# A change to a kernel

A Trainium2 kernel in Tile. Each change is traced through the code before it is run; then its result is given, and at the end why.

## The inputs

From the reference program:

~~~python
D_MODEL = 1024
BATCH = 1
SEQ = 512
DEPTH = 2
GRID_W = 64
CTX_LEN = 256
HEAD_DIM = 64
N_HEADS_A = 8
N_KV_A = 2
N_HEADS_B = 8
N_HEADS_C = 8
N_KV_C = 2
MIX_WIDTH = HEAD_DIM * (N_HEADS_A + N_HEADS_B + N_HEADS_C)
Q_BLOCK = 128
NB_ROWS = 8
NB_COLS = 16
WINDOW = 128
ROPE_THETA = 10000.0
EPS = 1e-6
IN_SIZES = (
    N_HEADS_A * HEAD_DIM, N_KV_A * HEAD_DIM, N_KV_A * HEAD_DIM,
    N_HEADS_B * HEAD_DIM, N_HEADS_B * HEAD_DIM, N_HEADS_B * HEAD_DIM,
    N_HEADS_C * HEAD_DIM, N_KV_C * HEAD_DIM, N_KV_C * HEAD_DIM,
    MIX_WIDTH,
)
IN_WIDTH = sum(IN_SIZES)
kernel_name = "hybrid_parallel_groups_flow_backbone"
_drawn_inputs = setup_inputs
def setup_inputs(seed: int = 0) -> dict:
    key = jax.random.key(seed)
    ks = jax.random.split(key, 14)
    f32 = jnp.float32
    n_rel = (2 * NB_ROWS - 1, 2 * NB_COLS - 1)
    return {
        "x": jax.random.normal(ks[0], (BATCH, SEQ, D_MODEL), f32),
        "c": jax.random.normal(ks[1], (BATCH, D_MODEL), f32),
        "ctx": jax.random.normal(ks[2], (BATCH, CTX_LEN, D_MODEL), f32),
        "c_ctx": jax.random.normal(ks[3], (D_MODEL,), f32),
        "norm_w": 1.0 + 0.05 * jax.random.normal(ks[4], (DEPTH, D_MODEL), f32),
        "ada_w": jax.random.normal(ks[5], (DEPTH, D_MODEL, 3 * D_MODEL), f32) * D_MODEL ** -0.5,
        "ada_b": 0.02 * jax.random.normal(ks[6], (DEPTH, 3 * D_MODEL), f32),
        "w_in": jax.random.normal(ks[7], (DEPTH, D_MODEL, IN_WIDTH), f32) * D_MODEL ** -0.5,
        "w_out": jax.random.normal(ks[8], (DEPTH, MIX_WIDTH, D_MODEL), f32) * MIX_WIDTH ** -0.5,
        "q_norm_a": 1.0 + 0.05 * jax.random.normal(ks[9], (DEPTH, HEAD_DIM), f32),
        "k_norm_a": 1.0 + 0.05 * jax.random.normal(ks[10], (DEPTH, HEAD_DIM), f32),
        "rpb_b": 0.1 * jax.random.normal(ks[11], (DEPTH, N_HEADS_B) + n_rel, f32),
        "sink_c": 0.5 * jax.random.normal(ks[12], (DEPTH, N_HEADS_C), f32),
        "final_norm_w": 1.0 + 0.05 * jax.random.normal(ks[13], (D_MODEL,), f32),
    }
def setup_inputs(seed=0):
    import zlib
    import numpy as np
    out = dict(_drawn_inputs(seed))
    spreads = {}
    factors = {'norm_w': 2.723,
     'ada_b': 2.702,
     'q_norm_a': 8.0,
     'k_norm_a': 8.0,
     'rpb_b': 8.0,
     'sink_c': 64.0}
    for name, (base, spread) in spreads.items():
        noise = np.random.default_rng([zlib.crc32(name.encode()), seed]).standard_normal(out[name].shape)
        drawn = base * np.exp(spread * noise) if base else spread * noise
        out[name] = __import__('jax').numpy.asarray(drawn.astype(out[name].dtype))
    for name, factor in factors.items():
        out[name] = (out[name] * factor).astype(out[name].dtype)
    return out
~~~

## The kernel

This version passes the check below. Parts that the changes do not touch are left out, as marked.

~~~python
from contextlib import ExitStack
import numpy as np
import concourse.bacc as bacc
import concourse.bass as bass
import concourse.tile as tile
from concourse import mybir
from concourse.bass_utils import run_bass_kernel_spmd
from concourse.masks import make_identity
F32 = mybir.dt.float32
F32R = mybir.dt.float32r
AF = mybir.ActivationFunctionType
OP = mybir.AluOpType
AX = mybir.AxisListType
PSUM = bass.MemoryType.PSUM
D = 1024
KT = 8
NT = 512
NCX = 256
NA = NT + NCX
HD = 64
FT = 12
EPS = 1e-6
NEG = -1.0e30
RPB = 8 * 15 * 31
RPAD = 32
FT_ORDER = (0, 1, 2, 3, 8, 9, 10, 11, 4, 5, 6, 7)
PLAN = [[("kv", 0), ("c", 0)], [("v", 0), ("c", 1)], [("c", 2)], [("g", 0), ("c", 3)], [("b", 0)], [("b", 1)],
        [("v", 1), ("b", 2)], [("b", 3), ("g", 1)]]
KEEP = 3
RSPAN = 7 * 31 + 48
CFG = dict(hp=600, hpf=600, pj=2, T=2, O=1, P=6, qt=5, kt=3, vt=4, gt=4, wh=5, ws=3, pt=3, bm=2, tA=1, OT=1, u=1, tl=1, ab="pj", tR=1, map={}, ada=2, h0=300, h1=1000, a0=9, H=2, hr=0, cp="A", cv="A", w0="D", w1=("D", "D"), w2=(("D", "D"), ("D", "D")), hb="D", ws_="P")
WT_A_KV, WT_A, WT_BV, WT_BG = 0, 1, 5, 7
WF_BQ, WF_BK, WF_CQ, WF_CK, WF_CV, WF_CG = 0, 4, 8, 12, 13, 14
SM_C, SM_NW, SM_AB, SM_FW = 0, 16, 32, 80
SM_N = 88
BC_QN, BC_KN, BC_SINK = 0, 128, 256
BC_N = 272
EN = dict(qdk="D", q0="D", q1="P", q2="P", q3="P", cqlo="P", cklo="P", ckcp="D", cr0="P", cr1="P", cr2="P", sq="D", spl="DP", fin="P", tab="P")
def body(tc, xT, small, bcast, rpb, adaw, wt, wf, wo, trigA, trigC, mskB, mskC, outT):
    nc = tc.nc
    es = ExitStack()
    const = es.enter_context(tc.tile_pool(name="const", bufs=1))
    wpool = es.enter_context(tc.tile_pool(name="w", bufs=CFG["wh"]))
    hpool = es.enter_context(tc.tile_pool(name="h", bufs=16))
    qkv = es.enter_context(tc.tile_pool(name="qkv", bufs=1))
    dram = es.enter_context(tc.tile_pool(name="dram", bufs=1, space=bass.MemoryType.DRAM))
    ps = es.enter_context(tc.tile_pool(name="ps", bufs=1, space=PSUM))
    ident = const.tile([128, 128], F32)
    make_identity(nc, ident)
    identr = const.tile([128, 128], F32R)
    nc.vector.tensor_copy(identr, ident)
    sm = const.tile([128, SM_N], F32)
    nc.sync.dma_start(sm, small)
    bc = const.tile([128, BC_N], F32)
    nc.sync.dma_start(bc, bass.AP(tensor=bcast.tensor, offset=bcast.offset, ap=[[0, 128], [1, BC_N]]))
    ones = const.tile([128, 2], F32)
    nc.vector.memset(ones, 1.0)
    mhalf = const.tile([128, 8], F32)
    nc.vector.memset(mhalf, -0.5)
    onesw = const.tile([128, 64], F32)
    nc.vector.memset(onesw, 1.0)
    negsink = const.tile([128, 16], F32)
    nc.vector.tensor_scalar(negsink, bc[:, BC_SINK:BC_SINK + 16], -1.0, None, op0=OP.mult)
    def pj():
        return ps.tile([128, 512], F32, name="pj", bufs=CFG["pj"])
    Sbig = ps.tile([128, 1536], F32)
    def psT():
        return ps.tile([128, 512], F32, name="T", bufs=CFG["T"])
    def after(inst, name):
        tc.add_manual_dep(inst.ins, name, mybir.DependencyInfo(mybir.DependencyClass.NoSync,
                                                               mybir.DependencyReason.DATA), reason="bank")
    Obig = ps.tile([128, 512], F32)
    opv = {"half": 0}
    def psO():
        return Obig
    def half_O():
        opv["half"] ^= 1
        return Obig[:, 256 * opv["half"]:256 * opv["half"] + 256]
    silu_c = const.tile([128, KT, 2], F32)
    th_c = const.tile([128, KT, 2], F32)
    cT = sm[:, SM_C:SM_C + 16].rearrange("p (k s) -> p k s", s=2)
    nc.scalar.activation(th_c, cT, AF.Tanh, scale=0.5)
    nc.vector.scalar_tensor_tensor(silu_c, th_c, 1.0, cT, op0=OP.add, op1=OP.mult)
    nc.vector.tensor_scalar(silu_c, silu_c, 0.5, None, op0=OP.mult)
    modT = {(l, t): const.tile([128, KT, 2], F32, name=f"mod{l}_{t}") for l in range(2) for t in range(3)}
    ADA = [((0, 1, j), (0, 0, j)) for j in range(KT)] + [((0, 2, j), (0, 2, j + 1)) for j in range(0, KT, 2)]
    ADA += [((1, 1, j), (1, 0, j)) for j in range(KT)] + [((1, 2, j), (1, 2, j + 1)) for j in range(0, KT, 2)]
    def ada_load(k, pool, tag, bufs):
        sts = []
        for half in range(2):
            st = pool.tile([128, 4, 256], F32, name="ada", tag=tag, bufs=bufs)
            nc.sync.dma_start(st, adaw[k, half])
            sts.append(st)
        return sts
    def ada(k, sts, bank):
        pm = bank()
        nc.vector.memset(pm[:, 0:256], 0.0)
        for half, st in enumerate(sts):
# ... lines 99 to 101 left out
        sb = wpool.tile([128, 256], F32, name="adasb", bufs=1)
# ... lines 103 to 105 left out
        for i, (l, third, j) in enumerate(ADA[k]):
            m = modT[l, third][:, j, :]
            nc.vector.tensor_reduce(m, pm[:, 256 + i * 128:384 + i * 128].rearrange("p (g q) -> p q g", g=4)[:, 0:2, :],
                                    axis=AX.X, op=OP.add)
            if third == 1:
                nc.vector.tensor_scalar(m, m, abw[:, l, 0, j:j + 1], abw[:, l, 1, j:j + 1], op0=OP.mult, op1=OP.add)
            else:
                c = SM_AB + l * 24 + third * 8 + j
                nc.vector.tensor_scalar(m, m, sm[:, c:c + 1], None, op0=OP.add)
    abw = const.tile([128, 2, 2, KT], F32)
    for l in range(2):
        nw = sm[:, SM_NW + l * 8:SM_NW + l * 8 + 8]
        nc.vector.tensor_copy(abw[:, l, 0, :], nw)
        nc.vector.scalar_tensor_tensor(abw[:, l, 1, :], sm[:, SM_AB + l * 24 + 8:SM_AB + l * 24 + 16], 1.0, nw,
                                       op0=OP.add, op1=OP.mult)
    wlo = {"n": 0, "by": CFG["w0"]}
    def split(src, shape):
        hi = wpool.tile([128, 512], F32R, name="wh")
        lo = wpool.tile([128, 512], F32R, name="wl")
        nc.scalar.activation(hi, src, AF.Copy)
        wlo["n"] += 1
        eng = nc.vector if wlo["by"][wlo["n"] % len(wlo["by"])] == "D" else nc.gpsimd
        eng.tensor_sub(lo, src, hi.bitcast(F32))
        a, b = shape
        return hi.rearrange("p (a b) -> p a b", a=a), lo.rearrange("p (a b) -> p a b", a=a)
    def load_w1(dram_ap, i, shape):
        st = wpool.tile([128, 512], F32, name="ws", bufs=CFG["ws"])
        nc.sync.dma_start(st, dram_ap[:, i * 512:(i + 1) * 512])
        return split(st, shape)
    def load_w(dram_ap, shape):
        return [load_w1(dram_ap, i, shape) for i in range(2)]
    def load_wf(l, s):
        return load_w(wf[l, s], (4, 128))
    def load_wt(l, s):
        return load_w(wt[l, s, 0], (2, 256)) + load_w(wt[l, s, 1], (2, 256))
    hh, hl = {}, {}
    turn = {}
    def en(kind):
        turn[kind] = turn.get(kind, -1) + 1
        return nc.vector if EN[kind][turn[kind] % len(EN[kind])] == "D" else nc.gpsimd
    def cols(h, c0, n):
        return h[0][:, c0:c0 + n] if c0 < NT else h[1][:, c0 - NT:c0 - NT + n]
    def new_h():
        return (hpool.tile([128, NT], F32R, name="hL"), hpool.tile([128, NCX], F32R, name="hC"))
    def proj_f(l, s, need_ctx, bank, done):
        w = load_wf(l, s)
        for c0, n in ((0, NT), (NT, NCX)):
# ... lines 153 to 166 left out
    def proj_t(l, s, tiles, bank, done):
        banks = early.pop((l, s), None)
        w = None if banks else load_wt(l, s)
        for t2 in range(0, tiles, 2):
            p = banks.pop(0) if banks else bank()
            for t in range(0 if w is None else 2):
                i = 0
                c0 = (t2 + t) * 128
                for kt in range(KT):
                    wh, wl = w[kt // 2]
                    r = kt % 2
                    for a, b in ((hh, wh), (hh, wl), (hl, wh)):
                        nc.tensor.matmul(p[:, t * 256:(t + 1) * 256], cols(a[kt], c0, 128), b[:, r, :],
                                         start=(i == 0), stop=(i == 23))
                        i += 1
                    yield 3 * 256 / 2400
            with tc.high_priority(offset=CFG["hp"]):
                done(p[:, 0:512].rearrange("p (t c) -> p t c", t=2), t2)
    def add_sq(sums, x, kt, n, pool, bank=psO):
        sq = pool.tile([128, NT], F32, name="sq", bufs=3)
        nc.scalar.activation(sq[:, 0:n], x, AF.Square)
        if kt == 0:
            sums.append(sq)
            return
        en("sq").tensor_add(sums[0][:, 0:n], sums[0][:, 0:n], sq[:, 0:n])
        if kt == KT - 1:
            pss = bank()
            for t in range(n // 128):
                nc.tensor.matmul(pss[:, 2 * t:2 * t + 2], sums[0][:, t * 128:(t + 1) * 128], ones,
                                 start=(t == 0), stop=True, skip_group_check=True)
            sums.append(pss)
    def rstd_rows(pss, n, pool, out):
        k = n // 128
        rstd = pool.tile([128, 4], F32, name="rstd", bufs=2)
        nc.vector.tensor_scalar(rstd[:, 0:k], pss[:, 0:2 * k].rearrange("p (t s) -> p t s", s=2)[:, :, 0],
                                1.0 / D, EPS, op0=OP.mult, op1=OP.add)
        nc.gpsimd.tensor_tensor(rstd[:, 0:k], rstd[:, 0:k], mhalf[:, 0:k], op=OP.pow)
        for t in range(k):
            nc.tensor.transpose(out[:, t * 128:(t + 1) * 128], rstd[:, t:t + 1].to_broadcast([128, 128]), ident)
        return out
    xsrc = {0: [xT[kt * 128:(kt + 1) * 128, :] for kt in range(KT)]}
    SETS = ((0, NT), (NT, NA))
    with tc.tile_pool(name="p0", bufs=1, reuse_waits="tile") as p0:
        xs = {}
        rb = {}
        def load_x(s):
            c0, c1 = SETS[s]
            for kt in range(KT):
                x = p0.tile([128, c1 - c0], F32, name=f"x{s}", bufs=8)
                nc.sync.dma_start(x, xT[kt * 128:(kt + 1) * 128, c0:c1])
                xs[s, kt] = x
        def norm_x(s):
            n = SETS[s][1] - SETS[s][0]
            sums = []
            for kt in range(KT):
                add_sq(sums, xs[s, kt], kt, n, p0, lambda: Obig[:, s * 8:])
            r = p0.tile([128, n], F32, name=f"rb{s}")
            nc.scalar.activation(r, rstd_rows(sums[1], n, p0, Sbig[:, s * 512:s * 512 + n])[:, 0:n], AF.Copy)
            rb[s] = r
        def make_h(kt, s):
            A, B = [modT[0, t][:, kt, s:s + 1] for t in (1, 0)]
            n = SETS[s][1] - SETS[s][0]
            x = xs[s, kt]
            nc.vector.scalar_tensor_tensor(x, x, A, rb[s], op0=OP.mult, op1=OP.mult)
            nc.scalar.activation(hh[kt][s], x, AF.Identity, bias=B)
            if kt % 2 == s:
                nc.vector.scalar_tensor_tensor(hl[kt][s], x, B, hh[kt][s].bitcast(F32), op0=OP.add, op1=OP.subtract)
            else:
                nc.gpsimd.tensor_scalar(x, x, B, None, op0=OP.add)
                nc.gpsimd.tensor_sub(hl[kt][s], x, hh[kt][s].bitcast(F32))
        load_x(0)
        sts = {0: ada_load(0, p0, "ada", CFG["a0"])}
# ... lines 239 to 244 left out
        for kt in range(KT):
# ... lines 246 to 272 left out
    def newQ():
        return qkv.tile([128, NA], F32R, name="qt", bufs=CFG["qt"])
    def newK():
        return qkv.tile([128, 2, NA], F32R, name="kt", bufs=CFG["kt"])
    def newV():
        return qkv.tile([128, 6, 2, 2, 64], F32R, name="vt", bufs=CFG["vt"])
    def new_u(j):
        if j in (7, 8):
            t = newK()
            return [[(0, t[:, x])] for x in range(2)]
        if j == 9:
            t = qkv.tile([128, 2, NA], F32R, name="ut", tag="vt", bufs=CFG["vt"])
            return [[(0, t[:, x])] for x in range(2)]
        if j == 10:
            return [[(0, newQ())] for x in range(2)]
        return [[(0, a), (NT, b)] for a, b in (new_h(), new_h())]
    def split_u(t, uf, n, k):
        for (c0, hi), (_, lo) in zip(*t):
            c1 = min(n, c0 + hi.shape[-1])
            if c0 < n:
                nc.scalar.activation(hi[:, 0:c1 - c0], uf[:, c0:c1], AF.Copy)
                en("spl").tensor_sub(lo[:, 0:c1 - c0], uf[:, c0:c1], hi[:, 0:c1 - c0].bitcast(F32))
    def reload(l, j, pool):
        n = NT if l else NA
        ft = FT_ORDER[j]
        uf = pool.tile([128, NA], F32, name="uf", tag="gt", bufs=CFG["gt"])
        t = new_u(j)
        nc.sync.dma_start(uf[:, 0:n], udram[l, ft][:, 0:n])
        split_u(t, uf, n, j)
        ua[0][ft], ua[1][ft] = t
    def ucols(t, c0, n):
        b, tile_ = [x for x in t if x[0] <= c0][-1]
        return tile_[:, c0 - b:c0 - b + n]
    def load_wo(l, d):
        w = {}
        for i in (0, 2, 1):
            st = wpool.tile([128, 512], F32, name="ws", bufs=CFG["ws"])
            nc.sync.dma_start(st, wo[l, d, i])
            w[i] = split(st, (4, 128))
        return w
    def out_mm(p, w, ft, c0, n):
        wh, wl = w[ft // 4]
        r = ft % 4
        for i, (a, b) in enumerate(((wh, 0), (wh, 1), (wl, 0))):
            nc.tensor.matmul(p[:, 0:n], a[:, r, :], ucols(ua[b][ft], c0, n), start=(ft == FT_ORDER[0] and i == 0),
                             stop=(ft == FT_ORDER[-1] and i == 2))
    heads = {}
    out_banks = [pj, pj, lambda: Sbig[:, 0:512], psT, psT]
    def head(l, pool):
        n = NT
        for j in range(FT - KEEP):
            reload(l, j, pool)
        for d in range(CFG["H"]):
            w = load_wo(l, d)
            p = out_banks[d]()
            for j in range(FT - 1):
                while FT_ORDER[j] not in ua[0]:
                    yield 0.5
                out_mm(p, w, FT_ORDER[j], 0, n)
                yield 3 * n / 2400
            heads[d] = p, w
    for l in range(2):
        last = l == 1
        with tc.tile_pool(name=f"p1_{l}", bufs=1, reuse_waits="tile") as p1:
            mixers(tc, nc, l, last, p1, ps, const, dict(locals()))
        with tc.tile_pool(name=f"p2_{l}", bufs=1, reuse_waits="tile") as p2:
            gate = modT[l, 2]
            for si, (c0, c1) in enumerate(((0, NT),) if last else SETS):
                n = c1 - c0
                s = 0 if last else si
                wlo["by"] = CFG["w2"][l][si]
                pss = []
                xs = []
                for d in range(KT):
                    xr = p2.tile([128, NT], F32, name="xr", bufs=3)
                    nc.sync.dma_start(xr[:, 0:n], xsrc[l][d][:, c0:c1])
                    if si == 0 and d in heads:
                        p, w = heads.pop(d)
                        fts = FT_ORDER[-1:]
                    else:
                        w = load_wo(l, d)
                        p = out_banks[d % len(out_banks)]()
                        fts = FT_ORDER
                    for ft in fts:
                        out_mm(p, w, ft, c0, n)
                    x = p2.tile([128, n], F32, name=f"xn{si}", bufs=8)
                    nc.vector.scalar_tensor_tensor(x, p[:, 0:n], gate[:, d, s:s + 1], xr[:, 0:n],
                                                   op0=OP.mult, op1=OP.add)
                    add_sq(pss, x, d, n, p2)
                    if last:
                        nc.scalar.activation(x, x, AF.Copy, scale=sm[:, SM_FW + d:SM_FW + d + 1])
                    else:
                        if s == 0:
                            xd = dram.tile([128, NT], F32, name=f"x1_{d}")
                            nc.scalar.dma_start(xd, x)
                            xsrc.setdefault(1, []).append(xd)
                        z = p2.tile([128, n], F32, name=f"z{si}", bufs=8)
                        nc.scalar.activation(z, x, AF.Copy, scale=modT[1, 1][:, d, s:s + 1])
                        x = z
                    xs.append(x)
                rb = rstd_rows(pss[1], n, p2, psT())
                for kt in range(KT):
                    y = xs[kt]
                    nc.vector.tensor_mul(y, y, rb[:, 0:n])
                    if last:
                        (nc.scalar if kt % 2 else nc.sync).dma_start(outT[kt * 128:(kt + 1) * 128, c0:c1], y)
                        continue
                    if s == 0:
                        hh[kt], hl[kt] = [None, None], [None, None]
                    for h in (hh, hl):
                        h[kt][s] = hpool.tile([128, n], F32R, name="hC" if s else "hL")
                    B = modT[1, 0][:, kt, s:s + 1]
                    nc.scalar.activation(hh[kt][s], y[:, 0:n], AF.Identity, bias=B)
                    if CFG["hb"][kt % len(CFG["hb"])] == "P":
                        hf = p2.tile([128, NT], F32, name="hf", bufs=2)
                        nc.gpsimd.tensor_scalar(hf[:, 0:n], y[:, 0:n], B, None, op0=OP.add)
                        nc.gpsimd.tensor_sub(hl[kt][s], hf[:, 0:n], hh[kt][s].bitcast(F32))
                    else:
                        nc.vector.scalar_tensor_tensor(hl[kt][s], y[:, 0:n], B, hh[kt][s].bitcast(F32),
                                                       op0=OP.add, op1=OP.subtract)
    es.close()
def mixers(tc, nc, l, last, p1, ps, const, env):
    g_ = env
    en, tabk = g_["en"], g_["tabk"]
    (pj, Sbig, psT, psO, half_O, opv, after, ADA, wlo, proj_f, proj_t, ada, ada_load, ident, identr, bc, onesw, mhalf, negsink, udram, dram, hpool, rpb,
     trigA, trigC, mskB, mskC) = [g_[k] for k in (
         "pj", "Sbig", "psT", "psO", "half_O", "opv", "after", "ADA", "wlo", "proj_f", "proj_t", "ada", "ada_load", "ident", "identr", "bc", "onesw", "mhalf",
         "negsink", "udram", "dram", "hpool", "rpb", "trigA", "trigC", "mskB", "mskC")]
    nq = 4 if last else 6
    ncol = nq * 128
    need_cq = not last
    def slot(name, dt=F32):
        tag = CFG["map"].get(name, name)
        return p1.tile([128, NA], dt, name=name, tag=tag, bufs=CFG[tag])
    newQ, newK, newV = [g_[k] for k in ("newQ", "newK", "newV")]
    def newG():
        return slot("gt")
    turns = {}
    def copy(out, src, kind):
        n = turns[kind] = turns.get(kind, -1) + 1
        if CFG[kind][n % len(CFG[kind])] == "A":
            nc.scalar.activation(out, src, AF.Copy)
        else:
            nc.vector.tensor_copy(out, src)
    tabs = {}
    def tables_a(l, j):
        base = slot("P").rearrange("p (c t f) -> p c t f", c=2, f=64)
        nc.sync.dma_start(base, trigA)
        nw = p1.tile([128, 64], F32, name="nw", bufs=1)
# ... lines 422 to 424 left out
        for c in range(2):
            if j:
                t = tabk[c] = const.tile([128, 6, 64], F32, name=f"tabk{c}", bufs=1)
            else:
                t = p1.tile([128, 6, 64], F32, name=f"tabq{c}", tag=f"tab{c}", bufs=1)
# ... lines 430 to 432 left out
    def rope_a(p, t2, tabs, e):
        src = p[:, :, 0:128].rearrange("p t (h f) -> p t h f", h=2)
        if e is nc.gpsimd:
            qs = p1.tile([128, 4, 64], F32, name="qs", bufs=2)
            nc.scalar.activation(qs.rearrange("p (t h) f -> p t h f", t=2), src, AF.Copy)
            src = qs.rearrange("p (t h) f -> p t h f", t=2)
        sq = p1.tile([128, 4, 64], F32, name="tA", bufs=CFG["tA"])
        t1 = p1.tile([128, 4, 64], F32, name="tC", bufs=1)
        t2_ = p1.tile([128, 4, 64], F32, name="tB", bufs=CFG["tA"])
# ... lines 442 to 449 left out
        ss = p1.tile([128, 4], F32, name="ssA", bufs=2)
        nc.vector.tensor_reduce(ss, sq, axis=AX.X, op=OP.add)
# ... lines 452 to 457 left out
    def a_kv(bank):
        kd = [newK() for _ in range(2)]
        V = newV()
        def done(p, t2):
            r = rope_a(p, t2, tabk, nc.vector)
            next(r)
            v_copy(V, p[:, :, 128:256], t2)
            t1 = next(r)
            for t in range(2):
                qd = p1.tile([128, 2, 2, 2, 64], F32R, name="qd", bufs=2)
                src = t1[:, 2 * t:2 * t + 2, None, :].to_broadcast([128, 2, 2, 64])
                nc.scalar.activation(qd[:, :, 0], src, AF.Copy)
                en("qdk").tensor_sub(qd[:, :, 1], src, qd[:, :, 0].bitcast(F32))
                T = psT()
                for h in range(2):
                    for x in range(2):
                        nc.tensor.transpose(T[:, (2 * h + x) * 128:(2 * h + x + 1) * 128].bitcast(F32R),
                                            qd[:, h, x].rearrange("p d f -> p (d f)"), identr)
                for h in range(2):
                    nc.scalar.activation(kd[h][:, :, (t2 + t) * 128:(t2 + t + 1) * 128],
                                         T[:, h * 256:(h + 1) * 256].rearrange("p (x c) -> p x c", x=2), AF.Copy)
        yield from proj_t(l, WT_A_KV, 6, bank, done)
        return kd, V
    def v_copy(V, src, t2):
        src = src.rearrange("p t (h f) -> p t h f", h=2)
        hi = V[:, t2:t2 + 2, :, 0, :]
        copy(hi, src, "cv")
        nc.vector.tensor_sub(V[:, t2:t2 + 2, :, 1, :], src, hi.bitcast(F32))
    def g_silu(G, p, t2, off=128):
        src = p[:, :, off:off + 128]
        th = p1.tile([128, 2, 128], F32, name="th", bufs=1)
        nc.scalar.activation(th, src, AF.Tanh, scale=0.5)
        nc.vector.scalar_tensor_tensor(G[:, t2 * 128:(t2 + 2) * 128].rearrange("p (t c) -> p t c", t=2), th, 1.0,
                                       src, op0=OP.add, op1=OP.mult)
    def a_pair(i, bank):
        Q = [newQ() for _ in range(2)]
        G = newG()
        def done(p, t2):
            e = en(f"q{i}")
            r = rope_a(p, t2, tabs, e)
            next(r)
            g_silu(G, p, t2)
            t1 = next(r)
            qd = p1.tile([128, 4, 128], F32R, name="qd", bufs=2)
            nc.scalar.activation(qd[:, :, 0:64], t1, AF.Copy)
            e.tensor_sub(qd[:, :, 64:128], t1, qd[:, :, 0:64].bitcast(F32))
            T = psT()
            for t in range(2):
                for h in range(2):
                    nc.tensor.transpose(T[:, (2 * h + t) * 128:(2 * h + t + 1) * 128].bitcast(F32R),
                                        qd[:, 2 * t + h], identr)
            for h in range(2):
                nc.scalar.activation(Q[h][:, t2 * 128:(t2 + 2) * 128], T[:, h * 256:(h + 1) * 256], AF.Copy)
        yield from proj_t(l, WT_A + i, nq, bank, done)
        return Q, G
    def b_qk(i, bank):
        Q = [newQ() for _ in range(2)]
        def done_q(p, c0, n):
            for h in range(2):
                o, x = 64 * h, 64 * (1 - h)
                nc.scalar.activation(Q[h][o:o + 64, c0:c0 + n], p[o:o + 64], AF.Copy, scale=0.125)
                nc.vector.scalar_tensor_tensor(Q[h][x:x + 64, c0:c0 + n], p[o:o + 64], 0.125,
                                               Q[h][o:o + 64, c0:c0 + n].bitcast(F32),
                                               op0=OP.mult, op1=OP.subtract)
        yield from proj_f(l, WF_BQ + i, need_cq, bank, done_q)
        K = [newK() for _ in range(2)]
        def done_k(p, c0, n):
            for h in range(2):
                o, x = 64 * h, 64 * (1 - h)
                k = K[h]
                nc.scalar.activation(k[o:o + 64, 0, c0:c0 + n], p[o:o + 64], AF.Copy)
                nc.vector.tensor_sub(k[o:o + 64, 1, c0:c0 + n], p[o:o + 64], k[o:o + 64, 0, c0:c0 + n].bitcast(F32))
                nc.vector.tensor_copy(k[x:x + 64, :, c0:c0 + n], k[o:o + 64, :, c0:c0 + n].bitcast(F32))
        yield from proj_f(l, WF_BK + i, True, bank, done_k)
        return Q, K
    def b_v(m, bank):
        V = [newV() for _ in range(2)]
        def done(p, t2):
            for x in range(2):
                v_copy(V[x], p[:, :, x * 128:x * 128 + 128], t2)
        yield from proj_t(l, WT_BV + m, 6, bank, done)
        return V
    def b_g(m, bank):
        G = [newG() for _ in range(2)]
        def done(p, t2):
            for x in range(2):
                g_silu(G[x], p, t2, x * 128)
        yield from proj_t(l, WT_BG + m, nq, bank, done)
        return G
    def tables_c():
        for c in range(2):
            t = p1.tile([128, NT], F32, name=f"tabx{c}", tag=f"tab{c}", bufs=1)
            nc.sync.dma_start(t, trigC[c])
            tabs["C", c] = t
    def rowmajor(ap):
        return ap.rearrange("p (r c) -> p c r", r=8)
    def colmajor(ap):
        return ap.rearrange("p (c r) -> p c r", r=8)
    def rope_c(s, scale, need_ctx, bank):
        q = p1.tile([128, NT], F32, name="tA", bufs=CFG["tA"])
        r = slot("tR")
        def done(p, c0, n):
            if c0:
                nc.scalar.activation(r[:, NT:NA], p, AF.Copy, scale=scale)
            else:
                nc.scalar.activation(rowmajor(q), colmajor(p), AF.Copy, scale=scale)
        yield from proj_f(l, s, need_ctx, bank, done)
        sw = p1.tile([128, NT], F32, name="tB", bufs=CFG["tA"])
# ... lines 566 to 571 left out
    def c_q(i, bank):
        r = yield from rope_c(WF_CQ + i, 0.125, need_cq, bank)
        Q = [newQ() for _ in range(2)]
        for h in range(2):
            o, x = 64 * h, 64 * (1 - h)
            nc.scalar.activation(Q[h][o:o + 64, 0:ncol], r[o:o + 64, 0:ncol], AF.Copy)
            en("cqlo").tensor_sub(Q[h][x:x + 64, 0:ncol], r[o:o + 64, 0:ncol], Q[h][o:o + 64, 0:ncol].bitcast(F32))
        return Q
    def c_kv(bank):
        r = yield from rope_c(WF_CK, 1.0, True, bank)
        K = [newK() for _ in range(2)]
# ... lines 583 to 589 left out
        def done(p, c0, n):
            if c0:
                nc.scalar.activation(v[:, NT:NA], p, AF.Copy)
            else:
                nc.scalar.activation(rowmajor(v[:, 0:NT]), colmajor(p), AF.Copy)
        yield from proj_f(l, WF_CV, True, bank, done)
        V = newV()
        for t2 in range(0, 6, 2):
            T = psT()
# ... lines 599 to 602 left out
    def c_g(i, bank):
        G = newG()
        def done(p, c0, n):
            th = p1.tile([128, NT], F32, name="th", bufs=1)
            nc.scalar.activation(th[:, 0:n], p, AF.Tanh, scale=0.5)
            nc.vector.scalar_tensor_tensor(G[:, c0:c0 + n], th[:, 0:n], 1.0, p, op0=OP.add, op1=OP.mult)
        yield from proj_f(l, WF_CG + i, need_cq, bank, done)
        return G
    def c_pair(i, bank):
        Q = yield from c_q(i, bank)
        G = yield from c_g(i, bank)
        return Q, G
    def newP():
        return slot("P")
    def pt_copy(T, n):
        hi = p1.tile([128, 512], F32R, name="pth", bufs=CFG["pt"])
        lo = p1.tile([128, 512], F32R, name="ptl", bufs=CFG["pt"])
        copy(hi[:, 0:n], T[:, 0:n], "cp")
        nc.vector.tensor_sub(lo[:, 0:n], T[:, 0:n], hi[:, 0:n].bitcast(F32))
        return hi, lo
    def pv(O, v, pt, o, c0, n, first, final):
        for x in range(2):
            a = nc.tensor.matmul(O[:, c0:c0 + n], v, pt[x][:, o:o + n], start=first and x == 0,
                                 stop=final and x == 1, skip_group_check=True)
            if first and x == 0 and "last" in opv:
                after(a, opv["last"])
            if final and x == 1:
                opv["last"] = a.ins.name
    def o_out(O, OT, h, c0, n):
        tmp = p1.tile([64, 512], F32, name="otmp", bufs=1)
        nc.scalar.activation(tmp[:, 0:n], O[64:128, 0:n], AF.Copy)
        nc.vector.tensor_add(OT[64 * h:64 * h + 64, c0:c0 + n], O[0:64, 0:n], tmp[:, 0:n])
    class Unit:
        def __init__(self, c, h, K, v, sink=None, bm=None, tiles=()):
            self.c, self.h, self.Q, self.K, self.v, self.sink, self.bm, self.tiles = \
                c, h, c["Q"][h], K, v, sink, bm, tiles
        def stat(self, name, i, n=1):
            if name not in self.c:
                self.c[name] = p1.tile([128, 12], F32, name=name, bufs=2)
            return self.c[name][:, self.h * 6 + i:self.h * 6 + i + n]
        def OT(self):
            if "OT" not in self.c:
                self.c["OT"] = slot("OT")
            return self.c["OT"]
    class CtxUnit(Unit):
        def scores(self):
            S = Sbig[:, 0:512]
# ... lines 650 to 664 left out
        def values(self):
            T = psT()
# ... lines 667 to 672 left out
            O = half_O()
# ... lines 674 to 677 left out
    class GlobalUnit(Unit):
        def scores(self):
# ... lines 680 to 687 left out
            for i in self.tiles:
                S = Sbig[:, 768 * (i % 2):768 * (i % 2) + 768]
                nm = self.stat("negm", i)
                nc.vector.tensor_reduce(nm, S, axis=AX.X, op=OP.max, negate=True)
                P = newP()
# ... lines 693 to 695 left out
        def values(self):
            O = half_O()
            for k2 in range(0, 6, 2):
                T = psT()
# ... lines 700 to 710 left out
    KS = [(0, 1), (0, 1, 2), (1, 2, 3), (2, 3)]
    class BandUnit(Unit):
        def scores(self):
            self.P, self.pos = {}, {}
            place = {1: (128, 128, 512), 2: (768, 1024, 768), 0: (0, 0, 256), 3: (1024, 1280, 1024)}
            for pair in ((1, 2), (0, 3)):
# ... lines 717 to 727 left out
                for i in pair:
# ... lines 729 to 732 left out
                    P = newP()
# ... lines 734 to 743 left out
        def values(self):
            O = psO()
            for n, kb in enumerate((4, 5, 0, 1, 2, 3)):
                qs = [i for i in range(4) if kb in self.pos[i]]
                T = psT()
# ... lines 749 to 757 left out
    def units(kind, i, Q, K, V, G, extra):
        c = dict(kind=kind, i=i, Q=Q, G=G)
        out = []
        for h in range(2):
            if kind == "B":
                vh, k, sink = h, K[h], None
                box = []
                def bm(h=h, box=box):
                    if not box:
                        box.append(extra(2 * i + h))
                    return box[0]
# ... lines 769 to 782 left out
    def finish(c):
        kind, i, G, OT, sums, negm = [c[k] for k in ("kind", "i", "G", "OT", "sums", "negm")]
        if callable(G):
            G = G()
        if kind == "C":
            ex = p1.tile([128, 12], F32, name="ex", bufs=2)
# ... lines 789 to 792 left out
        rec = p1.tile([128, 2, 6], F32, name="rec", bufs=2)
        nc.vector.reciprocal(rec[:, :, 0:nq], sums.rearrange("p (h t) -> p h t", h=2)[:, :, 0:nq])
        if kind == "C":
            R = slot("tR")
        else:
            R = G
        R = R.rearrange("p (t h f) -> p t h f", h=2, f=64)
        u = slot("u")
        ft = {"A": 0, "B": 4, "C": 8}[kind] + i
# ... lines 802 to 805 left out
        for c0, n in ((0, 4), (4, nq - 4)):
            if not n:
                continue
            T = psT()
# ... lines 810 to 822 left out
        if ft in FT_ORDER[-KEEP:]:
# ... lines 824 to 826 left out
        else:
            d = dram.tile([128, NA], F32, name=f"u{l}_{ft}")
# ... lines 829 to 831 left out
    def chain(gens):
        for g in gens:
            yield from g
    def attend(pair):
        if pair is not None:
            c, us = pair
            for n, un in enumerate(us):
                sc = un.scores()
                yield from zipped(chain(pend), sc)
                pend.clear()
                pend.append(un.values())
            pend.append(finish(c))
# ... lines 844 to 879 left out
    def bias_b():
        def make(h):
            w = p1.tile([128, RSPAN], F32, name="wr", bufs=1)
# ... lines 883 to 885 left out
            BM = p1.tile([128, 1408], F32, name="bm", bufs=CFG["bm"])
            nc.sync.dma_start(BM, mskB)
            def fill(o, n, col):
                src = bass.AP(tensor=w.tensor, offset=w.offset + 264 - col, ap=[w.ap[0], [-1, n // 8], [-31, 8]])
                b = BM[:, o:o + n].rearrange("p (c r) -> p c r", r=8)
                nc.gpsimd.tensor_add(b, src, b)
            fill(0, 256, 16)
            fill(1152, 256, 0)
            fill(512, 384, 0)
            def bm(i):
                return BM[:, (0, 512, 256, 896)[i]:(512, 1152, 896, 1408)[i]]
            return bm
        return make
    def bias_c():
        m = p1.tile([128, 896], F32, name="msk", tag="bm", bufs=CFG["bm"])
        nc.sync.dma_start(m, mskC)
        def bm(i):
            return m[:, (384, 256, 0, 0)[i]:(896, 896, 640, 512)[i]]
        return bm
    ada_jobs = list(range(KT, len(ADA))) if l == 0 else []
    ada_next = []
    def ada_pre():
        if ada_jobs:
            job = ada_jobs.pop(0)
            ada_next.append((job, ada_load(job, p1, "bm", CFG["bm"])))
# ... lines 911 to 928 left out
    def one_ada():
        job, sts = ada_next.pop(0)
        ada(job, sts, {"T": psT, "pj": pj, "O": psO}[CFG["ab"]])
        ada_pre()
    TA = {"A": 16.5, "B": 12.5, "C": 12.5, None: 1.0}
    TC = 0.0 if last else 2.7
    tq = 5.3 if last else 7.8
    prev = None
    def step(gen, t, bank=pj):
        return weave(attend(prev) if prev else None, TA[prev[0]["kind"] if prev else None] + TC, gen, t)
    wlo["by"] = CFG["w1"][l]
# ... lines 940 to 942 left out
    def sbank():
        k = next(thirds)
        return Sbig[:, k * 512:(k + 1) * 512]
    if l == 0:
        tables_a(0, 1)
    KA, VA = step(a_kv(pj), 15.7)
    tables_a(l, 0)
    for i in range(4):
# ... lines 951 to 953 left out
        Q, G = step(with_ada(a_pair(i, pj), t) if i else a_pair(i, sbank), t)
# ... lines 955 to 961 left out
    def c_first():
        kvc.extend((yield from c_kv(pj)))
    made = {}
    time = dict(kv=15.7, c=2 * tq, b=7.8 + tq, v=15.7, g=15.7 * nq / 6)
    make = dict(kv=lambda i: c_first(), c=lambda i: c_pair(i, pj), b=lambda i: b_qk(i, pj),
                v=lambda i: b_v(i, pj), g=lambda i: b_g(i, pj))
    def work(items):
        for k, i in items:
            made[k, i] = yield from make[k](i)
    def work_step(items, n_ada=0):
        t = sum(time[k] for k, i in items)
        gen = work(items)
        step(with_ada(gen, t) if n_ada else gen, t)
    bmb = bias_b()
    n = 0
    for items in PLAN:
        work_step(items, CFG["ada"] if n < 5 else 0)
        n += 1
        if n <= 4:
            Q, G = made["c", n - 1]
            prev = units("C", n - 1, Q, kvc[0], kvc[1], G, bmc)
        else:
            i = n - 5
            Q, K = made["b", i]
            prev = units("B", i, Q, K, made["v", i // 2][i % 2],
                         lambda i=i: made["g", i // 2][i % 2], bmb)
    def rest():
        yield from attend(prev)
        yield from chain(pend)
    def urgent(gen):
        while True:
            with tc.high_priority(offset=CFG["hr"]):
                try:
                    x = next(gen)
                except StopIteration:
                    return
            yield x
# ... lines 999 to 1013 left out
def constants():
    f32 = np.float32
    freq = np.power(f32(10000.0), -np.arange(16, dtype=f32) / f32(16)).astype(f32)
    def trig(rows, cols):
        ang = np.concatenate([rows[:, None].astype(f32) * freq, cols[:, None].astype(f32) * freq], -1).astype(f32)
        return np.cos(ang).astype(f32), np.sin(ang).astype(f32)
    n = np.arange(512)
    cos, sin = trig(n % 8, n // 8)
    tA = np.zeros((2, 768, 64), f32)
# ... lines 1023 to 1025 left out
    tA = np.ascontiguousarray(tA.reshape(2, 6, 128, 64).transpose(2, 0, 1, 3))
# ... lines 1027 to 1033 left out
    mC[:, 512:640] = np.where(j[None] <= p[:, None], 0, NEG)
    def mb(qt, kts):
        qc = 16 * qt + p // 8
        cs = np.clip(qc - 8, 0, 48)
        kc = np.concatenate([16 * k + j // 8 for k in kts])
        ok = (kc[None] >= cs[:, None]) & (kc[None] < cs[:, None] + 16)
        return np.where(ok, 0, NEG).astype(f32)
# ... lines 1041 to 1043 left out
def kernel(x, c, ctx, c_ctx, norm_w, ada_w, ada_b, w_in, w_out, q_norm_a, k_norm_a, rpb_b, sink_c, final_norm_w):
# ... lines 1045 to 1064 left out
    wo = np.ascontiguousarray(w_out.reshape(2, 3, 4, 128, 8, 128).transpose(0, 4, 1, 3, 2, 5)).reshape(
        2, 8, 3, 128, 512)
    tA, tC, mB, mC = constants()
    a = ada_w.reshape(2, 2, 4, 128, 3, 8, 128)
    pair = [np.stack([a[l, ..., 1, :, :], a[l, ..., 0, :, :]], -2) for l in range(2)]
    gate = [a[l, ..., 2, :, :].reshape(2, 4, 128, 4, 2, 128) for l in range(2)]
# ... lines 1071 to 1076 left out
    aps = [nc.dram_tensor(f"{n}_dram", a.shape, mybir.dt.from_np(a.dtype), kind="ExternalInput").ap()
           for n, a in ins.items()]
    out = nc.dram_tensor("out_0_dram", (D, NT), F32, kind="ExternalOutput").ap()
    with tile.TileContext(nc, schedule_with_timeline_sim=bool(CFG["tl"])) as tc:
# ... lines 1081 to 1085 left out
~~~

## The check

Each version is built for the chip and then run in the instruction-level simulator with its race detector on. The run must end, and the outputs must be finite and agree with the reference within bounds. A version can fail by a data race, a semaphore race, a deadlock, NaN or inf, wrong values, a read of memory that it has not written, or a refusal by the build. The simulator fills memory that was never written with NaN and refuses most reads of bytes that still belong to an earlier tile. Tile gives a tile its slot at its first write; tiles of one tag take their slots in the order in which the code first writes them, while other ready work may be reordered; a deadlock over slots is found when the kernel is built.

## Change 1, to the kernel above

~~~diff
--- before.py
+++ after.py
@@ -27,8 +27,10 @@
 PLAN = [[("kv", 0), ("c", 0)], [("v", 0), ("c", 1)], [("c", 2)], [("g", 0), ("c", 3)], [("b", 0)], [("b", 1)],
         [("v", 1), ("b", 2)], [("b", 3), ("g", 1)]]
 KEEP = 3
+OUT_ORDER = [(0, 0), (1, 0)] + [(d, s) for d in (2, 3, 4, 5) for s in (0, 1)]
+OUT_ORDER += [(6, 0), (7, 0), (7, 1), (6, 1), (0, 1), (1, 1)]
 RSPAN = 7 * 31 + 48
-CFG = dict(hp=600, hpf=600, pj=2, T=2, O=1, P=6, qt=5, kt=3, vt=4, gt=4, wh=5, ws=3, pt=3, bm=2, tA=1, OT=1, u=1, tl=1, ab="pj", tR=1, map={}, ada=2, h0=300, h1=1000, a0=9, H=2, hr=0, cp="A", cv="A", w0="D", w1=("D", "D"), w2=(("D", "D"), ("D", "D")), hb="D", ws_="P")
+CFG = dict(hp=600, hpf=600, pj=2, T=2, O=1, P=6, qt=5, kt=3, vt=4, gt=4, wh=5, ws=3, pt=3, bm=2, tA=1, OT=1, u=1, tl=1, ab="pj", tR=1, map={}, ada=2, h0=300, h1=1000, a0=9, H=2, hr=0, cp="A", cv="A", w0="D", w1=("D", "D"), w2="D", wo=9, ws_="P")
 WT_A_KV, WT_A, WT_BV, WT_BG = 0, 1, 5, 7
 WF_BQ, WF_BK, WF_CQ, WF_CK, WF_CV, WF_CG = 0, 4, 8, 12, 13, 14
 SM_C, SM_NW, SM_AB, SM_FW = 0, 16, 32, 80
@@ -119,9 +121,9 @@
         nc.vector.scalar_tensor_tensor(abw[:, l, 1, :], sm[:, SM_AB + l * 24 + 8:SM_AB + l * 24 + 16], 1.0, nw,
                                        op0=OP.add, op1=OP.mult)
     wlo = {"n": 0, "by": CFG["w0"]}
-    def split(src, shape):
-        hi = wpool.tile([128, 512], F32R, name="wh")
-        lo = wpool.tile([128, 512], F32R, name="wl")
+    def split(src, shape, pool=wpool, bufs=CFG["wh"]):
+        hi = pool.tile([128, 512], F32R, name="wh", bufs=bufs)
+        lo = pool.tile([128, 512], F32R, name="wl", bufs=bufs)
         nc.scalar.activation(hi, src, AF.Copy)
         wlo["n"] += 1
         eng = nc.vector if wlo["by"][wlo["n"] % len(wlo["by"])] == "D" else nc.gpsimd
@@ -182,23 +184,20 @@
                     yield 3 * 256 / 2400
             with tc.high_priority(offset=CFG["hp"]):
                 done(p[:, 0:512].rearrange("p (t c) -> p t c", t=2), t2)
-    def add_sq(sums, x, kt, n, pool, bank=psO):
-        sq = pool.tile([128, NT], F32, name="sq", bufs=3)
-        nc.scalar.activation(sq[:, 0:n], x, AF.Square)
-        if kt == 0:
+    def add_sq(sums, x, n, pool, c0=0):
+        sq = pool.tile([128, NT], F32, name="sq" if sums else "sums", bufs=2)
+        nc.scalar.activation(sq[:, c0:c0 + n], x, AF.Square)
+        if not sums:
             sums.append(sq)
             return
-        en("sq").tensor_add(sums[0][:, 0:n], sums[0][:, 0:n], sq[:, 0:n])
-        if kt == KT - 1:
-            pss = bank()
-            for t in range(n // 128):
-                nc.tensor.matmul(pss[:, 2 * t:2 * t + 2], sums[0][:, t * 128:(t + 1) * 128], ones,
-                                 start=(t == 0), stop=True, skip_group_check=True)
-            sums.append(pss)
-    def rstd_rows(pss, n, pool, out):
+        en("sq").tensor_add(sums[0][:, c0:c0 + n], sums[0][:, c0:c0 + n], sq[:, c0:c0 + n])
+    def rstd_rows(sums, c0, n, pool, bank, out):
         k = n // 128
+        for t in range(k):
+            nc.tensor.matmul(bank[:, 2 * t:2 * t + 2], sums[0][:, c0 + t * 128:c0 + (t + 1) * 128], ones,
+                             start=(t == 0), stop=True, skip_group_check=True)
         rstd = pool.tile([128, 4], F32, name="rstd", bufs=2)
-        nc.vector.tensor_scalar(rstd[:, 0:k], pss[:, 0:2 * k].rearrange("p (t s) -> p t s", s=2)[:, :, 0],
+        nc.vector.tensor_scalar(rstd[:, 0:k], bank[:, 0:2 * k].rearrange("p (t s) -> p t s", s=2)[:, :, 0],
                                 1.0 / D, EPS, op0=OP.mult, op1=OP.add)
         nc.gpsimd.tensor_tensor(rstd[:, 0:k], rstd[:, 0:k], mhalf[:, 0:k], op=OP.pow)
         for t in range(k):
@@ -219,9 +218,10 @@
             n = SETS[s][1] - SETS[s][0]
             sums = []
             for kt in range(KT):
-                add_sq(sums, xs[s, kt], kt, n, p0, lambda: Obig[:, s * 8:])
+                add_sq(sums, xs[s, kt], n, p0)
             r = p0.tile([128, n], F32, name=f"rb{s}")
-            nc.scalar.activation(r, rstd_rows(sums[1], n, p0, Sbig[:, s * 512:s * 512 + n])[:, 0:n], AF.Copy)
+            out = rstd_rows(sums, 0, n, p0, Obig[:, s * 8:s * 8 + 8], Sbig[:, s * 512:s * 512 + n])
+            nc.scalar.activation(r, out[:, 0:n], AF.Copy)
             rb[s] = r
         def make_h(kt, s):
             A, B = [modT[0, t][:, kt, s:s + 1] for t in (1, 0)]
@@ -303,12 +303,12 @@
     def ucols(t, c0, n):
         b, tile_ = [x for x in t if x[0] <= c0][-1]
         return tile_[:, c0 - b:c0 - b + n]
-    def load_wo(l, d):
+    def load_wo(l, d, *room):
         w = {}
         for i in (0, 2, 1):
             st = wpool.tile([128, 512], F32, name="ws", bufs=CFG["ws"])
             nc.sync.dma_start(st, wo[l, d, i])
-            w[i] = split(st, (4, 128))
+            w[i] = split(st, (4, 128), *room)
         return w
     def out_mm(p, w, ft, c0, n):
         wh, wl = w[ft // 4]
@@ -337,59 +337,70 @@
             mixers(tc, nc, l, last, p1, ps, const, dict(locals()))
         with tc.tile_pool(name=f"p2_{l}", bufs=1, reuse_waits="tile") as p2:
             gate = modT[l, 2]
-            for si, (c0, c1) in enumerate(((0, NT),) if last else SETS):
-                n = c1 - c0
-                s = 0 if last else si
-                wlo["by"] = CFG["w2"][l][si]
-                pss = []
-                xs = []
-                for d in range(KT):
-                    xr = p2.tile([128, NT], F32, name="xr", bufs=3)
-                    nc.sync.dma_start(xr[:, 0:n], xsrc[l][d][:, c0:c1])
-                    if si == 0 and d in heads:
-                        p, w = heads.pop(d)
-                        fts = FT_ORDER[-1:]
-                    else:
-                        w = load_wo(l, d)
-                        p = out_banks[d % len(out_banks)]()
-                        fts = FT_ORDER
-                    for ft in fts:
-                        out_mm(p, w, ft, c0, n)
-                    x = p2.tile([128, n], F32, name=f"xn{si}", bufs=8)
-                    nc.vector.scalar_tensor_tensor(x, p[:, 0:n], gate[:, d, s:s + 1], xr[:, 0:n],
-                                                   op0=OP.mult, op1=OP.add)
-                    add_sq(pss, x, d, n, p2)
-                    if last:
-                        nc.scalar.activation(x, x, AF.Copy, scale=sm[:, SM_FW + d:SM_FW + d + 1])
-                    else:
-                        if s == 0:
-                            xd = dram.tile([128, NT], F32, name=f"x1_{d}")
-                            nc.scalar.dma_start(xd, x)
-                            xsrc.setdefault(1, []).append(xd)
-                        z = p2.tile([128, n], F32, name=f"z{si}", bufs=8)
-                        nc.scalar.activation(z, x, AF.Copy, scale=modT[1, 1][:, d, s:s + 1])
-                        x = z
-                    xs.append(x)
-                rb = rstd_rows(pss[1], n, p2, psT())
+            wlo["by"] = CFG["w2"]
+            sums = [[], []]
+            xs, ws = {}, {}
+            def block(d, s, c0, n, full):
+                xr = p2.tile([128, NT], F32, name="xr", bufs=3)
+                nc.sync.dma_start(xr[:, 0:n], xsrc[l][d][:, SETS[s][0] + c0:SETS[s][0] + c0 + n])
+                fts = FT_ORDER
+                if s == 0 and d in heads:
+                    p, w = heads.pop(d)
+                    fts = FT_ORDER[-1:]
+                else:
+                    if d not in ws:
+                        ws[d] = load_wo(l, d, p2, CFG["wo"])
+                    w = ws[d]
+                    p = out_banks[next(turn_out) % len(out_banks)]()
+                for ft in fts:
+                    out_mm(p, w, ft, SETS[s][0] + c0, n)
+                if c0 == 0:
+                    xs[s, d] = p2.tile([128, full], F32, name=f"xn{s}", bufs=8 if last else 3)
+                x = xs[s, d][:, c0:c0 + n]
+                nc.vector.scalar_tensor_tensor(x, p[:, 0:n], gate[:, d, s:s + 1], xr[:, 0:n],
+                                               op0=OP.mult, op1=OP.add)
+                add_sq(sums[s], x, n, p2, c0)
+                if last:
+                    nc.scalar.activation(x, x, AF.Copy, scale=sm[:, SM_FW + d:SM_FW + d + 1])
+                    return
+                if s == 0:
+                    xd = dram.tile([128, NT], F32, name=f"x1_{d}")
+                    nc.scalar.dma_start(xd, x)
+                    xsrc.setdefault(1, {})[d] = xd
+                z = p2.tile([128, n], F32, name=f"z{s}", bufs=8)
+                nc.scalar.activation(z, x, AF.Copy, scale=modT[1, 1][:, d, s:s + 1])
+                xs[s, d] = z
+            def normed(s, c0, n):
+                rb = rstd_rows(sums[s], c0, n, p2, psO(), psT())
                 for kt in range(KT):
-                    y = xs[kt]
+                    y = xs[s, kt][:, c0:c0 + n]
                     nc.vector.tensor_mul(y, y, rb[:, 0:n])
                     if last:
-                        (nc.scalar if kt % 2 else nc.sync).dma_start(outT[kt * 128:(kt + 1) * 128, c0:c1], y)
+                        (nc.scalar if kt % 2 else nc.sync).dma_start(outT[kt * 128:(kt + 1) * 128, c0:c0 + n], y)
                         continue
                     if s == 0:
                         hh[kt], hl[kt] = [None, None], [None, None]
                     for h in (hh, hl):
                         h[kt][s] = hpool.tile([128, n], F32R, name="hC" if s else "hL")
                     B = modT[1, 0][:, kt, s:s + 1]
-                    nc.scalar.activation(hh[kt][s], y[:, 0:n], AF.Identity, bias=B)
-                    if CFG["hb"][kt % len(CFG["hb"])] == "P":
-                        hf = p2.tile([128, NT], F32, name="hf", bufs=2)
-                        nc.gpsimd.tensor_scalar(hf[:, 0:n], y[:, 0:n], B, None, op0=OP.add)
-                        nc.gpsimd.tensor_sub(hl[kt][s], hf[:, 0:n], hh[kt][s].bitcast(F32))
-                    else:
-                        nc.vector.scalar_tensor_tensor(hl[kt][s], y[:, 0:n], B, hh[kt][s].bitcast(F32),
-                                                       op0=OP.add, op1=OP.subtract)
+                    nc.scalar.activation(hh[kt][s], y, AF.Identity, bias=B)
+                    nc.vector.scalar_tensor_tensor(hl[kt][s], y, B, hh[kt][s].bitcast(F32),
+                                                   op0=OP.add, op1=OP.subtract)
+            turn_out = iter(range(100))
+            for _ in heads:
+                next(turn_out)
+            if last:
+                for d in range(KT - 1):
+                    block(d, 0, 0, NT, NT)
+                for c0 in (0, 256):
+                    block(KT - 1, 0, c0, 256, NT)
+                    normed(0, c0, 256)
+            else:
+                for d, s in OUT_ORDER:
+                    block(d, s, 0, SETS[s][1] - SETS[s][0], SETS[s][1] - SETS[s][0])
+                    if (d, s) == (KT - 1, 0):
+                        normed(0, 0, NT)
+                normed(1, 0, NCX)
     es.close()
 def mixers(tc, nc, l, last, p1, ps, const, env):
     g_ = env
~~~

### Trace

**Step 1. The hunks in order.**
- Constants: adds `OUT_ORDER`; `w2` becomes the string "D", `hb` goes, `wo=9` is new.
- `split`: takes a pool and a buffer count (tags wh, wl).
- `add_sq`, `rstd_rows`: running sum gets its own tag "sums" (2 slots), "sq" goes from 3 to 2, column offset `c0` added; the reduction matmuls move into `rstd_rows`, on a bank passed in (Obig).
- `norm_x`: new call forms.
- `load_wo`: passes `*room` on.
- Output phase: `block` and `normed` replace the loops; p2 tags wh, wl (9 each), xn0/xn1 (3, or 8 when last), z0/z1 (8), sq, sums, xr, rstd; banks from `turn_out`.

**Step 2. Configuration.** `wlo["by"] = CFG["w2"]` gives "D"; `wlo["by"][n % 1]` is "D", so Vector subtracts. The only printed use of `CFG["hb"]` is removed. `split` defaults to `wpool` and 5, the pool's former count, so other callers keep their slots.

**Step 3. Do the order and the weights cover every block?** The pairs are (0,0),(1,0), then (2..5, 0 and 1), then (6,0),(7,0),(7,1),(6,1),(0,1),(1,1): 16 pairs, each once. (0,0) and (1,0) find their `d` in `heads` (H=2) and pop it. (0,1) and (1,1) have s=1, skip `heads`, and load since `d not in ws`. `heads` itself is filled in `head`, whose call site is not printed, but the old code took it the same way.

Slots of wh: d=2 takes 0–2, d=3 3–5, d=4 6–8, d=5 can take 0–2, d=6 3–5, d=7 6–8, d=0 0–2, and d=1 those of d=6 or d=7. d=5 needs d=2 finished, and (2,1) is earlier. d=0 needs d=5 finished, and (5,1) is earlier. d=1 needs slots of d=6 or d=7; (7,1) and (6,1) both stand before (1,1). No cycle arises. With `last`, d=2..7 go in order.

**Step 4. PSUM banks.** `for _ in heads: next(turn_out)` consumes two numbers before any pop, so (2,0) takes index 2, `Sbig[:, 0:512]`; (2,1) and (3,0) take T; (3,1) and (4,0) take pj. The pj slots held by the heads are read by the gating operation of (0,0) and (1,0), both earlier. Each out_mm group starts at `ft == FT_ORDER[0] and i == 0` in a bank of its own. The closure reads `turn_out` only after it is assigned.

**Step 5. Can `normed(0, 0, NT)` overwrite live u data?** After (7,0) it takes 16 hL tiles, while four ctx blocks remain. `new_u` puts u for j=0..6 and 11 in `(0, a), (NT, b)`: eight j times two gives 16 hL tiles, all full. The ctx blocks use c0=512, and `ucols` picks `[x for x in t if x[0] <= c0][-1]`, hence the hC part. The last hL reader is therefore in (7,0), already written before `normed(0, ...)`. hC is taken over only by `normed(1, 0, NCX)`, after (1,1). The j=7..10 tiles live in qkv tags and are not touched. The lists `hh[kt]`, `hl[kt]` are renewed at s=0 before s=1 fills them.

**Step 6. Sums.** The first call finds the list empty and takes "sums"; later calls take "sq". In p2 two lists fill two slots; in p0 norm_x for the two sets likewise. For s=1 only columns 0..255 are written, and `rstd_rows` with k=2 reads 0..255.

In the last layer d=0..6 add 512 columns; d=7 with c0=0 adds 0..255, and `normed(0, 0, 256)` reads just these, holding all eight terms. Then c0=256 writes and reads sq[:, 256:512] and completes the upper half before `normed(0, 256, 256)`. No unwritten column is read.

**Step 7. Does the shared Obig lose a statistic?** Matmul t=0 has start, the others do not. The Trainium skill's PSUM page says start clears the bits of the whole bank in the written quadrants, and a later write overwrites where the bit is clear. So columns 2..7 are overwritten, not accumulated onto. The next `normed` starts on columns 0:2, which the previous tensor_scalar reads, so Tile orders it behind that read. In p0 set 0 uses 0..7 and set 1 8..15; clearing bits leaves the data, and each column pair is a single write. Attention groups in Obig stand before `normed` in the code, and Tile keeps that order within Obig. Same-bank reads and PE writes within Obig are serialised by Tile.

**Step 8. Last-layer halves.** `xs[s, d]` is made at c0=0 with width 512. The block for c0=256 reuses that tile, loads `xsrc[1][7][:, 256:512]` into xr[:, 0:256], and calls `out_mm` with columns 256..511, inside the base-0 tile. ws[7] is reused. `normed` scales `y` per half and stores to outT[:, 0:256] and [:, 256:512]. xn0 has 8 slots there, so all eight survive to the second half. Squares are taken before the in-place scaling, as the old order was.

**Step 9. Layer 0's short tiles.** xn has 3 slots; a tile is read by add_sq, the x1 store and z, and never later, because `xs[s, d] = z`. z has eight per set. `xsrc[1]` becomes a dict, filled for all eight d by the s=0 blocks; `xsrc[0]` stays a list, and both are indexed by d.

**Step 10. Space.** p2, layer 0: xr 6144, wh 18432, wl 18432, xn0 6144, xn1 3072, sq 4096, sums 4096, z0 16384, z1 8192, rstd 64: 85056 bytes, against about 61500 before. Printed persistent pools: const about 6560, wpool 27648, hpool 49152, qkv 58368: 141728. Sum 226784, above the 212992 of a 208 KiB limit. Is that a refusal?

The printed p1 tags of the passing version: gt 12288, P 18432, OT, tR and u 9216, nw 256, tab 4096, tA/tB/tC 5120, qs 2048, ssA 64, qd 4096, th 2048, pth/ptl 12288, otmp 2048, small statistics 512, wr 1088, bm 11264: 84864, beside the same persistent pools. That is 226592 and it builds, so 208 KiB is not the limit here. The new peak is 192 bytes above p1's printed part, and p1 has left-out lines that may add tiles. The total stays 2592 bytes under 229376 (224 KiB). It probably fits, though left-out lines keep this from being exact.

**Step 11. Operands.** Gating reads one PSUM tensor and one SBUF tensor; `tensor_mul` takes `y` from SBUF and `rb` from PSUM. GpSimd gets only the SBUF `pow`. All are legal, and the removed `hf` path leaves no reader.

**Step 12. Forecast.** The riskiest access is the early hL takeover, closed by the base choice in `ucols` and by the place of `normed(0, 0, NT)` after (7,0). The remaining doubt is SBUF space, a possible refusal. A pass is forecast.

Verdict before the run: it passes the check (chance of passing: 84 in 100).

### Result

The version passed the check.

## Why change 1 passed

A near version deadlocked:

~~~text
DeadlockException: Deadlock detected!
Tile wh_7549 (needed by I-7551, InstActivation from kernel.py::127) is waiting for a slot of tag 'wh' (without tag= or offset=, a tile's tag is its name) of pool 'w' (bufs=5); all of that tag's slots are held by wh_7350, wh_7356, wh_7362, wh_7537, wh_7543.
Tile xr_7963 (needed by I-7964, InstDMACopy from kernel.py::345) is waiting for a slot of tag 'xr' (without tag= or offset=, a tile's tag is its name) of pool 'p2_0' (bufs=3); all of that tag's slots are held by xr_7773, xr_7787, xr_7897.
[cut]
~~~

From that version to this one:

~~~diff
--- before.py
+++ after.py
@@ -185,6 +185,6 @@
             with tc.high_priority(offset=CFG["hp"]):
                 done(p[:, 0:512].rearrange("p (t c) -> p t c", t=2), t2)
-    def add_sq(sums, x, n, pool, c0=0, room=NT):
-        sq = pool.tile([128, NT], F32, name="sq", bufs=3)
+    def add_sq(sums, x, n, pool, c0=0):
+        sq = pool.tile([128, NT], F32, name="sq" if sums else "sums", bufs=2)
         nc.scalar.activation(sq[:, c0:c0 + n], x, AF.Square)
         if not sums:
@@ -346,12 +346,13 @@
                 fts = FT_ORDER
                 if s == 0 and d in heads:
-                    p, ws[d] = heads.pop(d)
+                    p, w = heads.pop(d)
                     fts = FT_ORDER[-1:]
                 else:
                     if d not in ws:
                         ws[d] = load_wo(l, d, p2, CFG["wo"])
+                    w = ws[d]
                     p = out_banks[next(turn_out) % len(out_banks)]()
                 for ft in fts:
-                    out_mm(p, ws[d], ft, SETS[s][0] + c0, n)
+                    out_mm(p, w, ft, SETS[s][0] + c0, n)
                 if c0 == 0:
                     xs[s, d] = p2.tile([128, full], F32, name=f"xn{s}", bufs=8 if last else 3)
~~~

The place where the change could most easily have broken is the life of the two head weight sets in pool `w`. `head` calls `load_wo(l, d)` without `*room`, so each of d=0 and d=1 takes three `wh` tiles from `w`: six tiles, `bufs=5`. The sixth fits only if one of the first five tiles is released first.

In this version `p, w = heads.pop(d)` keeps the set only to the last matmuls of block (d, 0). `FT_ORDER` ends with ft 7, which uses `w[1]`, so the d=0 tiles `w[0]` and `w[2]` have their last reader inside `head`. Blocks (0,1) and (1,1) find `d not in ws` and load anew into p2.

The near version wrote `p, ws[d] = heads.pop(d)`, so (0,1) and (1,1) read the head tiles again, near the end of `OUT_ORDER`. The message fits: `wh_7549` waits while five `wh` tiles, likely three of d=0 and two of d=1, hold pool `w`. Block (1,0) then likely cannot finish, and it and blocks behind it hold all three `xr` slots, so (0,1) never frees d=0.

The rule, that a tile keeps its slot until its last reader, comes from the code and the message. The deadlock was found at build. The diff's other hunk, which gives the running sums a tag of their own, touches no `wh` tile, and the printed lines of the message do not name `sq`.

On a chip. No chip run of this version is shown, and a pass in the simulator leaves that open.

The trace in hindsight. Steps 3 and 5 carried the forecast. Step 3 names the deciding fact, that (0,1) and (1,1) "skip `heads`, and load since `d not in ws`", but counts only the nine p2 slots; the six head tiles against the five `wh` slots of pool `w` are never counted. Step 12 ranks the hL takeover as riskiest, while the near version broke on `wh`.

The result settles step 10's doubt: the kernel builds, although the printed sum of 226784 bytes exceeds the roughly 208 KiB that the Trainium skill's SBUF page calls usable. Step 3 leaned on the unprinted call site of `head`, step 5 on `finish` for j=11, and step 10 on left-out tiles.

To carry over. When blocks are reordered so that a weight set is reused late, count the tiles of each tag held until that late reader against that tag's `bufs` in the pool that the set came from, including sets loaded earlier by another routine.
